# Rebalancing on-chip memory: stage and temporary slot counts, early-only constants moved to the first mixer's pool, merged prompt splits and respaced fill steps

A Trainium2 kernel in Tile, reviewed for correctness before it was run.

## The reference

~~~python
import math
import jax, jax.numpy as jnp
from jax import lax
import numpy as np
D_MODEL = 1024
BATCH = 1
SEQ = 256
DEPTH = 2
DEC_BATCH = 1
DEC_SEQ = 512
PAST_LEN = 128
M_HEADS = 4
M_QK_DIM = 256
M_V_DIM = 256
M_CHUNK = 128
M_IN = 2 * M_HEADS * M_QK_DIM + 2 * M_HEADS * M_V_DIM + 4 * M_HEADS
A_HEADS = 16
A_KV_HEADS = 4
A_GROUP = A_HEADS // A_KV_HEADS
A_HEAD_DIM = 64
WINDOW = 128
A_BLOCK = 128
A_SPAN = A_BLOCK + 2 * WINDOW
A_IN = A_HEADS * A_HEAD_DIM + 2 * A_KV_HEADS * A_HEAD_DIM
NUM_BUCKETS = 32
MAX_DISTANCE = 128
D_FF = 2816
CONV_WIDTH = 3
EPS = 1e-6
N_MIXERS = 2
N_MLSTM_LAYERS = (DEPTH + 1) // 2
N_ATTN_LAYERS = DEPTH // 2
kernel_name = 'hybrid_mlstm_swa_convffn_encoder'
def rmsnorm(x, g):
    xf = x.astype(jnp.float32)
    y = xf * lax.rsqrt(jnp.mean(xf * xf, axis=-1, keepdims=True) + EPS)
    return (y * g.astype(jnp.float32)).astype(x.dtype)
def mlstm_scan(q, k, v, ig, lf):
    B, H, S, DK = q.shape
    DV = v.shape[-1]
    nc = S // M_CHUNK
    chunk = lambda t: jnp.moveaxis(t.reshape(B, H, nc, M_CHUNK, *t.shape[3:]), 2, 0)
    xs = (chunk(q), chunk(k), chunk(v), chunk(ig), chunk(lf))
    tril = jnp.tril(jnp.ones((M_CHUNK, M_CHUNK), dtype=bool))
    def step(carry, inp):
        C, n, m = carry
        qc, kc, vc, igc, lfc = inp
        b = jnp.cumsum(lfc, axis=-1)
        log_d = b[..., :, None] - b[..., None, :] + igc[..., None, :]
        log_d = jnp.where(tril, log_d, -jnp.inf)
        m_inter = b + m[..., None]
        m_t = jnp.maximum(jnp.max(log_d, axis=-1), m_inter)
        s = jnp.einsum('bhtd,bhsd->bhts', qc, kc) * jnp.exp(log_d - m_t[..., None])
        w_inter = jnp.exp(m_inter - m_t)[..., None]
        num = jnp.einsum('bhts,bhse->bhte', s, vc) + w_inter * jnp.einsum('bhtd,bhde->bhte', qc, C)
        den = jnp.sum(s, axis=-1, keepdims=True) + w_inter * jnp.einsum('bhtd,bhd->bht', qc, n)[..., None]
        h = num / jnp.maximum(jnp.abs(den), jnp.exp(-m_t)[..., None])
        b_last = b[..., -1]
        log_w = b_last[..., None] - b + igc
        m_new = jnp.maximum(b_last + m, jnp.max(log_w, axis=-1))
        decay = jnp.exp(b_last + m - m_new)
        w = jnp.exp(log_w - m_new[..., None])
        C_new = decay[..., None, None] * C + jnp.einsum('bhs,bhsd,bhse->bhde', w, kc, vc)
        n_new = decay[..., None] * n + jnp.einsum('bhs,bhsd->bhd', w, kc)
        return (C_new, n_new, m_new), h
    init = (jnp.zeros((B, H, DK, DV), jnp.float32), jnp.zeros((B, H, DK), jnp.float32),
            jnp.zeros((B, H), jnp.float32))
    _, hs = lax.scan(step, init, xs)
    return jnp.moveaxis(hs, 0, 2).reshape(B, H, S, DV)
def mlstm_mixer(h, w_in, b_gate, head_g, w_out):
    B, S, _ = h.shape
    qk = M_HEADS * M_QK_DIM
    vw = M_HEADS * M_V_DIM
    proj = h @ w_in
    q = proj[..., :qk]
    k = proj[..., qk:2 * qk]
    v = proj[..., 2 * qk:2 * qk + vw]
    o = proj[..., 2 * qk + vw:2 * qk + 2 * vw]
    gates = (proj[..., 2 * qk + 2 * vw:] + b_gate).astype(jnp.float32).reshape(B, S, 2, 2, M_HEADS)
    gates = jnp.transpose(gates, (2, 3, 0, 4, 1))
    heads = lambda t, d: jnp.transpose(t.reshape(B, S, M_HEADS, d), (0, 2, 1, 3)).astype(jnp.float32)
    qh = heads(q, M_QK_DIM) * (M_QK_DIM ** -0.5)
    kh = heads(k, M_QK_DIM)
    vh = heads(v, M_V_DIM)
    h_fwd = mlstm_scan(qh, kh, vh, gates[0, 0], jax.nn.log_sigmoid(gates[0, 1]))
    rev = lambda t: jnp.flip(t, axis=2)
    h_bwd = rev(mlstm_scan(rev(qh), rev(kh), rev(vh), rev(gates[1, 0]),
                           rev(jax.nn.log_sigmoid(gates[1, 1]))))
    hs = h_fwd + h_bwd
    hs = hs * lax.rsqrt(jnp.mean(hs * hs, axis=-1, keepdims=True) + EPS) * head_g.astype(jnp.float32)[None, :, None, :]
    hs = jnp.transpose(hs, (0, 2, 1, 3)).reshape(B, S, vw).astype(h.dtype)
    return (hs * jax.nn.sigmoid(o)) @ w_out
def t5_bucket(rel):
    nb = NUM_BUCKETS // 2
    max_exact = nb // 2
    ret = jnp.where(rel > 0, nb, 0)
    n = jnp.abs(rel)
    nf = jnp.maximum(n, 1).astype(jnp.float32)
    large = max_exact + (jnp.log(nf / max_exact) / math.log(MAX_DISTANCE / max_exact)
                         * (nb - max_exact)).astype(jnp.int32)
    large = jnp.minimum(large, nb - 1)
    return ret + jnp.where(n < max_exact, n, large)
def swa_mixer(h, w_in, sink, rel_bias, w_out):
    B, S, _ = h.shape
    qw = A_HEADS * A_HEAD_DIM
    kw = A_KV_HEADS * A_HEAD_DIM
    proj = h @ w_in
    q = proj[..., :qw].reshape(B, S, A_KV_HEADS, A_GROUP, A_HEAD_DIM)
    k = proj[..., qw:qw + kw].reshape(B, S, A_KV_HEADS, A_HEAD_DIM)
    v = proj[..., qw + kw:].reshape(B, S, A_KV_HEADS, A_HEAD_DIM)
    k_pad = jnp.pad(k, ((0, 0), (WINDOW, WINDOW), (0, 0), (0, 0)))
    v_pad = jnp.pad(v, ((0, 0), (WINDOW, WINDOW), (0, 0), (0, 0)))
    a_idx = jnp.arange(A_BLOCK)[:, None]
    c_idx = jnp.arange(A_SPAN)[None, :]
    rel = c_idx - WINDOW - a_idx
    band = jnp.abs(rel) <= WINDOW
    bias = jnp.transpose(rel_bias.astype(jnp.float32)[t5_bucket(rel)], (2, 0, 1))
    bias = bias.reshape(A_KV_HEADS, A_GROUP, A_BLOCK, A_SPAN)
    sink_l = sink.astype(jnp.float32).reshape(1, A_KV_HEADS, A_GROUP, 1, 1)
    scale = A_HEAD_DIM ** -0.5
    def block(i):
        qb = lax.dynamic_slice_in_dim(q, i * A_BLOCK, A_BLOCK, axis=1)
        kb = lax.dynamic_slice_in_dim(k_pad, i * A_BLOCK, A_SPAN, axis=1)
        vb = lax.dynamic_slice_in_dim(v_pad, i * A_BLOCK, A_SPAN, axis=1)
        s = jnp.einsum('bqkgd,bckd->bkgqc', qb, kb).astype(jnp.float32) * scale + bias
        key_pos = i * A_BLOCK - WINDOW + jnp.arange(A_SPAN)
        valid = band & ((key_pos >= 0) & (key_pos < S))[None, :]
        s = jnp.where(valid, s, -jnp.inf)
        m = jnp.maximum(jnp.max(s, axis=-1, keepdims=True), sink_l)
        p = jnp.exp(s - m)
        denom = jnp.sum(p, axis=-1, keepdims=True) + jnp.exp(sink_l - m)
        ob = jnp.einsum('bkgqc,bckd->bqkgd', p / denom, vb.astype(jnp.float32))
        return ob.astype(h.dtype)
    outs = lax.map(block, jnp.arange(S // A_BLOCK))
    outs = jnp.moveaxis(outs, 0, 1).reshape(B, S, qw)
    return outs @ w_out
def conv_ffn(h, w_up, conv_w, conv_b, w_down):
    u = h @ w_up
    u = lax.conv_general_dilated(u, conv_w[:, None, :], window_strides=(1,),
                                 padding=((CONV_WIDTH // 2, CONV_WIDTH // 2),),
                                 dimension_numbers=('NWC', 'WIO', 'NWC'),
                                 feature_group_count=2 * D_FF) + conv_b
    g = u[..., :D_FF]
    val = u[..., D_FF:]
    return (jax.nn.silu(g) * val) @ w_down
def trunk(x, c, adaln_w, adaln_b, norm_g, mlstm_w_in, mlstm_b_gate, mlstm_head_g, mlstm_w_out,
          attn_w_in, attn_sink, attn_w_out, rel_bias, ffn_w_up, ffn_conv_w, ffn_conv_b, ffn_w_down,
          final_g):
    for l in range(DEPTH):
        mod = jax.nn.silu(c) @ adaln_w[l] + adaln_b[l]
        sh1, sc1, g1, sh2, sc2, g2 = [t[:, None, :] for t in jnp.split(mod, 6, axis=-1)]
        h = rmsnorm(x, norm_g[l, 0]) * (1 + sc1) + sh1
        if l % N_MIXERS == 0:
            j = l // N_MIXERS
            y = mlstm_mixer(h, mlstm_w_in[j], mlstm_b_gate[j], mlstm_head_g[j], mlstm_w_out[j])
        else:
            j = l // N_MIXERS
            y = swa_mixer(h, attn_w_in[j], attn_sink[j], rel_bias, attn_w_out[j])
        x = x + g1 * y
        h = rmsnorm(x, norm_g[l, 1]) * (1 + sc2) + sh2
        x = x + g2 * conv_ffn(h, ffn_w_up[l], ffn_conv_w[l], ffn_conv_b[l], ffn_w_down[l])
    return rmsnorm(x, final_g)
def setup_inputs(seed: int = 0) -> dict:
    key = jax.random.key(seed)
    ks = jax.random.split(key, 24)
    nrm = lambda k, shape, s: jax.random.normal(k, shape, jnp.float32) * s
    d = D_MODEL
    ig_bias = nrm(ks[6], (N_MLSTM_LAYERS, 2, 1, M_HEADS), 0.1)
    f_bias = 3.0 + 3.0 * jax.random.uniform(ks[7], (N_MLSTM_LAYERS, 2, 1, M_HEADS), jnp.float32)
    b_gate = jnp.concatenate([ig_bias, f_bias], axis=2).reshape(N_MLSTM_LAYERS, 4 * M_HEADS)
    return {
        'x_prompt': nrm(ks[0], (BATCH, SEQ, d), 1.0),
        'x_sample': nrm(ks[1], (DEC_BATCH, DEC_SEQ, d), 1.0),
        'c_prompt': nrm(ks[2], (BATCH, d), 1.0),
        'c_sample': nrm(ks[3], (DEC_BATCH, d), 1.0),
        'adaln_w': nrm(ks[4], (DEPTH, d, 6 * d), 0.5 * d ** -0.5),
        'adaln_b': nrm(ks[5], (DEPTH, 6 * d), 0.02),
        'norm_g': 1.0 + nrm(ks[8], (DEPTH, 2, d), 0.05),
        'mlstm_w_in': nrm(ks[9], (N_MLSTM_LAYERS, d, M_IN), d ** -0.5),
        'mlstm_b_gate': b_gate,
        'mlstm_head_g': 1.0 + nrm(ks[10], (N_MLSTM_LAYERS, M_HEADS, M_V_DIM), 0.05),
        'mlstm_w_out': nrm(ks[11], (N_MLSTM_LAYERS, M_HEADS * M_V_DIM, d), (M_HEADS * M_V_DIM) ** -0.5),
        'attn_w_in': nrm(ks[12], (N_ATTN_LAYERS, d, A_IN), d ** -0.5),
        'attn_sink': nrm(ks[13], (N_ATTN_LAYERS, A_HEADS), 0.5),
        'attn_w_out': nrm(ks[14], (N_ATTN_LAYERS, A_HEADS * A_HEAD_DIM, d), (A_HEADS * A_HEAD_DIM) ** -0.5),
        'rel_bias': nrm(ks[15], (NUM_BUCKETS, A_HEADS), 0.5),
        'ffn_w_up': nrm(ks[16], (DEPTH, d, 2 * D_FF), d ** -0.5),
        'ffn_conv_w': nrm(ks[17], (DEPTH, CONV_WIDTH, 2 * D_FF), CONV_WIDTH ** -0.5),
        'ffn_conv_b': nrm(ks[18], (DEPTH, 2 * D_FF), 0.02),
        'ffn_w_down': nrm(ks[19], (DEPTH, D_FF, d), D_FF ** -0.5),
        'final_g': 1.0 + nrm(ks[20], (d,), 0.05),
    }
def reference(x_prompt, x_sample, c_prompt, c_sample, adaln_w, adaln_b, norm_g, mlstm_w_in,
              mlstm_b_gate, mlstm_head_g, mlstm_w_out, attn_w_in, attn_sink, attn_w_out, rel_bias,
              ffn_w_up, ffn_conv_w, ffn_conv_b, ffn_w_down, final_g):
    y_prompt = trunk(x_prompt, c_prompt, adaln_w, adaln_b, norm_g, mlstm_w_in, mlstm_b_gate,
                     mlstm_head_g, mlstm_w_out, attn_w_in, attn_sink, attn_w_out, rel_bias,
                     ffn_w_up, ffn_conv_w, ffn_conv_b, ffn_w_down, final_g)
    y_sample = trunk(x_sample, c_sample, adaln_w, adaln_b, norm_g, mlstm_w_in, mlstm_b_gate,
                     mlstm_head_g, mlstm_w_out, attn_w_in, attn_sink, attn_w_out, rel_bias,
                     ffn_w_up, ffn_conv_w, ffn_conv_b, ffn_w_down, final_g)
    return (y_prompt, y_sample)
_drawn_inputs = setup_inputs
def setup_inputs(seed=0):
    import zlib
    import numpy as np
    out = dict(_drawn_inputs(seed))
    spreads = {}
    factors = {'mlstm_head_g': 6.641, 'attn_sink': 40.988, 'rel_bias': 2.807, 'ffn_conv_b': 7.192}
    for name, (base, spread) in spreads.items():
        noise = np.random.default_rng([zlib.crc32(name.encode()), seed]).standard_normal(out[name].shape)
        drawn = base * np.exp(spread * noise) if base else spread * noise
        out[name] = __import__('jax').numpy.asarray(drawn.astype(out[name].dtype))
    for name, factor in factors.items():
        out[name] = (out[name] * factor).astype(out[name].dtype)
    return out
~~~

## The kernel before

This version passed the check below.

Parts that the change does not touch are left out, as marked.

~~~python
from contextlib import ExitStack, contextmanager
from itertools import chain
import numpy as np
import concourse.bacc as bacc
import concourse.bass as bass
import concourse.tile as tile
from concourse import mybir
from concourse.bass_utils import run_bass_kernel_spmd
F32 = mybir.dt.float32
R = mybir.dt.float32r
AF = mybir.ActivationFunctionType
ALU = mybir.AluOpType
P = 128
D = 1024
KC = D // P
T = 768
SEQS = ((256, 768), (0, 256))
SAMPLE, PROMPT = (256, 768, 0), (0, 256, 1)
RANGES = ((256, 512, 0), (512, 768, 0), PROMPT)
H = T // 2
HALVES = ((0, H, None), (H, T, None))
GAP = 4
TG = T + GAP
DEPTH = 2
FF = 2816
FC = FF // P
NPART = FC // 2
EPS = 1e-6
LAG = 3
GROUP = 3
AHEAD = 6
HELD = float("inf")
BIG = 1.0e30
WINDOW = 128
CT = 0
BG = CT + 16
NG = BG + 2
AB = NG + 32
SEL = AB + 96
SOON = SEL + 4
CW = SOON
CB = CW + 264
HG = CB + 88
FG = HG + 8
SK = FG + 8
NCST = SK + 16
ID = 0
MF = ID + P
MB = MF + P
OH = MB + P
NKC = OH + 512
U_MIN = 0
U_MOUT = 16
U_AIN = 20
U_AOUT = 26
U_FFN = 30
N_UNITS = U_FFN + DEPTH * NPART * 3
PAIRED = (0, 4, 1, 5, 2, 6, 3, 7)
# ... lines 59 to 62 left out
class Norm:
# ... lines 64 to 102 left out
    def stages(self):
# ... lines 104 to 109 left out
        else:
            pm = net.pa()
            for b in range(nb):
                for i, sq in enumerate(self.sums):
                    net.mm(pm[:, 2 * b : 2 * b + 2], sq[:, b * P : (b + 1) * P], net.inv, i == 0, i == len(self.sums) - 1)
        r = net.nt.tile([P, nb], F32, tag="nr", name=net.nm("nr"), bufs=3)
        mean = pm[:, : 2 * nb].rearrange("p (b s) -> p b s", s=2)[:, :, 0]
        if self.last:
            nc.scalar.activation(r, mean, AF.Copy, bias=EPS)
        else:
            nc.vector.tensor_scalar(r, mean, EPS, None, ALU.add)
        self.power = nc.gpsimd.tensor_tensor(r, r, net.mhalf[:, :nb], ALU.pow)
        yield self.gap
        def spread():
            pr = net.pa()[:, : self.n]
            for b in range(nb):
                net.mm(pr[:, b * P : (b + 1) * P], r[:, b : b + 1].to_broadcast([P, P]), net.ident, True, True)
            return pr
        pr = spread()
        net.twin = spread() if self.last and self.on_pe == 3 else None
        yield from self.apply(self.x, pr, self.rng)
    def run(self):
# ... lines 132 to 135 left out
class Net:
    def __init__(self, tc, ctx, io):
        self.tc, self.nc, self.io = tc, tc.nc, io
        pool = lambda n, **k: ctx.enter_context(tc.tile_pool(name=n, bufs=1, **k))
        self.cp = pool("consts")
        self.hp = pool("acts")
        self.stg = pool("stage")
        self.big = pool("big")
        self.nt = pool("normtmp")
        self.psp = pool("psum", space=bass.MemoryType.PSUM)
        self.dp = pool("scratch", space=bass.MemoryType.DRAM)
# ... lines 147 to 162 left out
    def advance(self, rng, until=None):
        for p in list(self.pend):
            while p[1] == rng and p[0] != until:
                p[0] = next(p[2], None)
                if p[0] is None:
# ... lines 168 to 174 left out
    def ready(self, rng):
        for p in list(self.pend):
            if p[1][0] < rng[1] and rng[0] < p[1][1]:
                for _ in p[2]:
                    pass
# ... lines 180 to 184 left out
    def banks(self, fixed):
        with self.tc.tile_pool(name="ps", bufs=1, space=bass.MemoryType.PSUM, reuse_waits="tile") as self.pb:
            self.bank = [self.pb.tile([P, 512], F32, name=self.nm("ps")) for _ in range(4)] if fixed else None
            yield
    def ps(self):
        if self.bank is None:
            return self.pb.tile([P, 512], F32, tag="ps", name=self.nm("ps"), bufs=4)
        self.turn += 1
        return self.bank[self.turn % 4]
    def pa(self):
        return self.psp.tile([P, 512], F32, tag="pa", name=self.nm("pa"), bufs=4)
    def slab(self, shape, dt=F32):
        return self.big.tile(shape, dt, tag="slab", name=self.nm("slab"), bufs=6)
    def tmp(self, shape, dt=F32):
        return self.nt.tile(shape, dt, tag="nt", name=self.nm("nt"), bufs=8)
    def cst(self, col, n=1):
        return self.cstt[:, col : col + n]
    def mm(self, out, lhsT, rhs, start, stop):
        self.nc.tensor.matmul(out, lhsT, rhs, start=start, stop=stop)
    def fp_copy_split(self, hi, lo, src, scale=None):
        nc = self.nc
        if scale is None:
            nc.scalar.copy(hi, src)
            return nc.vector.tensor_tensor(lo, src, hi.bitcast(F32), ALU.subtract)
        else:
            nc.scalar.activation(hi, src, AF.Copy, scale=scale)
            return nc.vector.scalar_tensor_tensor(lo, src, scale, hi.bitcast(F32), ALU.mult, ALU.subtract)
    def raw(self, src):
        t = self.stg.tile([P, 1024], F32, tag="raw", name=self.nm("raw"), bufs=5)
        self.nc.sync.dma_start(t, src)
        return t
    def load(self, u, h):
        return self.raw(self.io["w"][u, :, h * 1024 : (h + 1) * 1024])
    def split(self, src):
        hi = self.stg.tile([P, 1024], R, tag="whi", name=self.nm("whi"), bufs=3)
        lo = self.stg.tile([P, 1024], R, tag="wlo", name=self.nm("wlo"), bufs=3)
        self.fp_copy_split(hi, lo, src)
        return hi, lo
    def halves(self, u):
        for h in range(2):
            yield h, self.early.pop((u, h), None) or self.split(self.load(u, h))
    def ahead(self, u, h):
        hi, lo = (self.stg.tile([P, 1024], R, tag=t, name=self.nm(t), bufs=3) for t in ("whi", "wlo"))
        self.early[u, h] = hi, lo
        return self.fp_copy_split(hi, lo, self.load(u, h))
    def step(self, gen, n=1):
        for _ in range(n):
            next(gen, None)
# ... lines 233 to 273 left out
            ps = self.ps()
            o = ps[:, :256]
            for k in range(KC):
                wh, wl = ws[k // 4]
                ah, al = self.hh[:, k, t * P : (t + 1) * P], self.hl[:, k, t * P : (t + 1) * P]
                self.mm(o, ah, wh[:, k % 4], k == 0, False)
                self.mm(o, al, wh[:, k % 4], False, False)
                self.mm(o, ah, wl[:, k % 4], False, k == KC - 1)
            evac(t, o)
    def setup(self):
        nc, io, cp = self.nc, self.io, self.cp
        self.cstt = cp.tile([P, NCST], F32, name="cstt")
        nc.sync.dma_start(self.cstt[:, :SOON], io["cst"][:, :SOON])
        self.kct = cp.tile([P, 3 * P], F32, name="kct")
        nc.sync.dma_start(self.kct[:, :P], io["kc"][:, :P])
        self.ident = self.kct[:, ID : ID + P]
        self.ones = cp.tile([P, P], F32, name="ones")
        nc.vector.memset(self.ones, 1.0)
        self.inv = cp.tile([P, 2], F32, name="inv")
        nc.vector.memset(self.inv, 1.0 / D)
        self.mhalf = cp.tile([P, 8], F32, name="mhalf")
        nc.vector.memset(self.mhalf, -0.5)
        self.silc = cp.tile([P, KC, 32], F32, name="silc")
        nc.vector.memset(self.silc, 0.0)
        nc.scalar.activation(
            self.silc[:, :, 0:2], self.cst(CT, 16).rearrange("p (k s) -> p k s", s=2), AF.Silu
        )
        crow = self.nt.tile([16, P], F32, tag="nt", name="crow0", bufs=8)
        nc.sync.dma_start(crow, io["crow"])
        nc.scalar.activation(crow, crow, AF.Silu)
        rows = self.dp.tile([16, P], F32, name="crows")
        nc.sync.dma_start(rows, crow)
        self.crow = bass.AP(tensor=rows.tensor, offset=rows.offset, ap=[[0, 1], [1024, 2], [1, 1024]])
        self.mod = [cp.tile([P, 48, 2], F32, name=f"mod{l}") for l in range(DEPTH)]
        self.gain = [[cp.tile([P, KC, 2], F32, name=f"gain{l}{i}") for i in range(2)] for l in range(DEPTH)]
        self.zh = self.hp.tile([P, 4, 4, H], R, name="zh")
        self.zl = self.hp.tile([P, 4, 4, H], R, name="zl")
        flat = lambda z: z.rearrange("p a b c -> p (a b c)").rearrange("p (k t) -> p k t", k=KC)
        self.hh, self.hl = flat(self.zh), flat(self.zl)
    def load_x(self, src, ranges=RANGES, xt=None):
        xt = xt or [self.slab([P, 4, T]) for _ in range(2)]
        for c0, c1, _ in ranges:
            for i in range(2):
                self.nc.sync.dma_start(xt[i][:, :, c0:c1], src[:, 4 * i : 4 * i + 4, c0:c1])
        return xt
    def save_x(self, xt, dst, rng):
        c0, c1, _ = rng
        for i in range(2):
            self.nc.sync.dma_start(dst[:, 4 * i : 4 * i + 4, c0:c1], xt[i][:, :, c0:c1])
    def warm(self, o, n):
        for _ in range(n):
            self.mm(o[:, :P], self.ones, self.ones, True, True)
    def adaln_g(self, l, grp):
        nc = self.nc
        fetch = lambda k: self.raw(
            self.io["adaln_w"][l, k * P : (k + 1) * P, grp * 1024 : (grp + 1) * 1024]
        )
        part = [fetch(0), fetch(1)]
        yield
        ps = self.ps()
        for k in range(0, KC, 2):
            with self.tc.manual_schedule(engines={mybir.EngineType.PE}):
                for z in (1, 0):
                    for g in range(4):
                        self.mm(
                            ps[32 * g : 32 * g + 32, :256], self.silc[:, k + z, :],
                            part[z][:, g * 256 : (g + 1) * 256], k + 1 - z == 0, k + 1 - z == KC - 1,
                        )
            if k < KC - 2:
                part = [fetch(k + 2), fetch(k + 3)]
                yield
                yield
        sb = self.stg.tile([P, 2, P], F32, tag="raw", name=self.nm("sb"), bufs=5)
        nc.vector.tensor_copy(sb[:, 0], ps[:, :P])
        nc.scalar.copy(sb[:, 1], ps[:, P : 2 * P])
        yield
        pt = self.ps()[:, : 2 * P]
        for b in range(2):
            nc.tensor.transpose(pt[:, b * P : (b + 1) * P], sb[:, b], self.ident)
        src = pt.rearrange("p (b g s) -> p g b s", b=2, g=4)
        dst = self.mod[l][:, grp * 8 : (grp + 1) * 8, :].rearrange("p (g b) s -> p g b s", g=4)
        ab = self.cst(AB + 48 * l + 8 * grp, 8).rearrange("p (g b) -> p g b", g=4)
# ... lines 356 to 361 left out
                    self.gain[l][i][:, :, s], self.mod[l][:, grp * 8 : (grp + 1) * 8, s], 1.0,
                    self.cst(NG + (2 * l + i) * 8, 8), ALU.add, ALU.mult,
                )
    def adaln_v(self, columns, pool):
        nc = self.nc
        stt = nc.vector.scalar_tensor_tensor
        row = pool.tile([P, 2, 1024], F32, name="crow")
        with self.tc.issue_after(self.loaded.ins):
            nc.sync.dma_start(row, self.crow.to_broadcast([P, 2, 1024]))
        junk = pool.tile([P, 1024], F32, name="junk")
        fetch = lambda i: self.raw(self.io["adaln_t"][columns[i]])
        nxt = fetch(0)
        yield
        for i, at in enumerate(columns):
            w, nxt = nxt, fetch(i + 1) if i + 1 < len(columns) else None
            l, j = divmod(at, 48)
            mod = self.mod[l]
            with ExitStack() as order:
                if i == 0:
                    order.enter_context(self.tc.issue_after(self.opened.ins))
                for s in range(2):
                    nc.vector.tensor_tensor_reduce(
                        out=junk, in0=w, in1=row[:, s], scale=1.0, scalar=self.cst(AB + 48 * l + j),
                        op0=ALU.mult, op1=ALU.add, accum_out=mod[:, j, s : s + 1],
                    )
# ... lines 387 to 394 left out
    def modulated(self, l, i):
        nc = self.nc
        def apply(x, pr, rng):
            c0, c1, q = rng
            for c in range(KC):
                t = self.tmp([P, c1 - c0])
                sh = self.mod[l][:, 24 * i + c, q : q + 1]
                nc.vector.scalar_tensor_tensor(t, x(c), self.gain[l][i][:, c, q : q + 1], pr, ALU.mult, ALU.mult)
# ... lines 403 to 407 left out
    def output(self, x, pr, rng):
        nc = self.nc
        end = rng is RANGES[-1]
        if rng is not RANGES[1]:
            side = self.tmp([P, rng[1] - rng[0]])
            nc.scalar.copy(side, self.twin if end else pr)
        for c in range(KC):
            turn = c in ((2, 5), (), (2, 5))[2 if end else rng is RANGES[1]]
            with ExitStack() as order:
                if rng is RANGES[1] and c > 3:
                    for ins in self.ends:
                        order.enter_context(self.tc.issue_after(ins))
# ... lines 420 to 422 left out
                else:
                    nc.vector.scalar_tensor_tensor(x(c), x(c), self.cst(FG + c), pr, ALU.mult, ALU.mult)
            queue = nc.scalar if end and c in (1, 2, 5, 7) else nc.sync
            queue.dma_start(self.io["y"][:, c, rng[0] : rng[1]], x(c))
            if rng is RANGES[1] and c == 1:
                yield 1.95
            elif c % 2:
# ... lines 430 to 486 left out
    def mlstm(self, pool):
        nc, io = self.nc, self.io
        T6 = T // P
        G = 36
        A = self.slab([P, 4, T])
        B = self.slab([P, 4, T])
# ... lines 493 to 507 left out
        md = self.dp.tile([G, T], F32, name="mrows")
# ... lines 509 to 526 left out
        aT = pool.tile([P, T6, G], F32, name="aT")
        eT = pool.tile([P, T6, G], F32, name="eT")
        def columns(src, dst):
            pt = self.pa()[:, : T6 * G]
            for t in range(T6):
                nc.tensor.transpose(pt[:, t * G : (t + 1) * G], src[:, t * P : (t + 1) * P], self.ident[0:G, 0:G])
            nc.vector.tensor_copy(dst, pt.rearrange("p (t g) -> p t g", g=G))
        hsT = [self.slab([P, 4, T]) for _ in range(2)]
        closing = []
        def maxima(h, mb):
            for d in range(2):
                r = d * 32 + h
                nc.sync.dma_start(mb[:, d], md[r : r + 1, :].to_broadcast([P, T]))
        def close(h, hq, ss, t0, t1, s0, s1):
            for ti in range(t0, t1):
                hs = hq[ti - t0]
                nc.scalar.activation(hs, hs, AF.Copy, scale=ss[:, ti : ti + 1])
            for c in range(2):
                pt = self.pa()
                for ti in range(t0, t1):
                    nc.tensor.transpose(
                        pt[:, (ti - t0) * P : (ti - t0 + 1) * P], hq[ti - t0][:, c * P : (c + 1) * P], self.ident
                    )
                ch = 2 * h + c
# ... lines 551 to 553 left out
        for h in range(4):
# ... lines 555 to 564 left out
            while now:
# ... lines 566 to 568 left out
                for q in range(2):
# ... lines 570 to 573 left out
                    if h:
                        self.step(self.fill)
                now = next(todo, None)
                if h:
                    self.step(self.fillp)
            qt, kt = qk
            def values():
# ... lines 581 to 583 left out
                def evac(t, o):
                    low = self.fp_copy_split(v[:, 0, t, :256], v[:, 1, t, :256], o)
                    if h == 0 and t == 2:
                        self.third = low
                    if t % 2 == 0 or (h and t != 5):
                        self.step(self.fill)
                    if h and t % 2:
                        self.step(self.fillp)
                self.gemmN(U_MIN + 3 * h + 2, evac, None if h else (decay, lambda: maxima(0, mb)))
                return v
            if h == 0:
                v = values()
                columns(a, aT)
            pts = {}
            for q, (s0, s1) in enumerate(SEQS):
                n = (s1 - s0) // P
                for j in range(n):
                    kj = s0 // P + j
                    ks = slice(kj * P, (kj + 1) * P)
                    S = self.pa()[:, : s1 - s0]
                    for c in range(2):
                        self.mm(S, kt[:, 0, c, ks], qt[:, 0, c, s0:s1], c == 0, False)
                        self.mm(S, kt[:, 0, c, ks], qt[:, 1, c, s0:s1], False, False)
                        self.mm(S, kt[:, 1, c, ks], qt[:, 0, c, s0:s1], False, c == 1)
                    w = (n + 1) * P
                    nb = (j + 1) * P
                    E = pool.tile([P, 640], F32, tag="E", name=self.nm("E"), bufs=2)
                    ab = aT[:, kj, 32 + h : 33 + h]
                    af = aT[:, kj, h : h + 1]
                    act = nc.scalar.activation
                    for d, base in ((1, j * P), (0, nb)):
                        mask = self.kct[:, (MF, MB)[d] : (MF, MB)[d] + P]
                        if h:
                            nc.gpsimd.tensor_tensor(E[:, base : base + P], mb[:, d, ks], mask, ALU.add)
                        else:
                            nc.vector.scalar_tensor_tensor(
                                E[:, base : base + P], mb[:, d, ks], (af, ab)[d], mask, ALU.subtract, ALU.max
                            )
                    if j:
                        act(E[:, : j * P], mb[:, 1, s0 : s0 + j * P], AF.Exp, bias=ab, scale=-1.0)
                    if h:
                        act(E[:, j * P : nb], E[:, j * P : nb], AF.Exp, bias=ab, scale=-1.0)
                        act(E[:, nb : nb + P], E[:, nb : nb + P], AF.Exp, bias=af, scale=-1.0)
                    else:
                        act(E[:, j * P : nb + P], E[:, j * P : nb + P], AF.Exp, scale=-1.0)
                    if j < n - 1:
                        act(E[:, nb + P : w], mb[:, 0, (kj + 1) * P : s1], AF.Exp, bias=af, scale=-1.0)
                    nc.vector.tensor_tensor(E[:, :nb], S[:, :nb], E[:, :nb], ALU.mult)
                    nc.vector.tensor_tensor(E[:, nb:w], S[:, j * P :], E[:, nb:w], ALU.mult)
                    if q == 0:
                        t = [pool.tile([P, 640], R, tag="PT", name=self.nm("PT"), bufs=8) for _ in range(2)]
                        self.fp_copy_split(t[0][:, :w], t[1][:, :w], E[:, :w])
                        pts[q, j, 0] = [x[:, nb:w] for x in t]
                        pts[q, j, 1] = [x[:, :nb] for x in t]
                    else:
                        for d, cols in ((0, slice(nb, w)), (1, slice(0, nb))):
                            m = cols.stop - cols.start
                            pts[q, j, d] = [self.tmp([P, m], R) for _ in range(2)]
                            self.fp_copy_split(*pts[q, j, d], E[:, cols])
            if h:
                v = values()
            if h == 0:
                with self.tc.issue_after(self.third.ins):
                    nc.vector.tensor_tensor(F, F, M, ALU.add)
                nc.scalar.activation(F, F, AF.Exp, scale=-1.0)
                columns(F, eT)
            if h:
                for c in range(2):
                    self.ahead(U_MIN + (3 * h + 3, 12)[h == 3], c)
            if h < 3:
                soon = self.slab([P, 4, T])
                maxima(h + 1, soon)
            if h % 2 == 0:
                nc.gpsimd.memset(hsT[h // 2][:, 0, 0:1], 0.0)
            ss = pool.tile([P, T6], F32, tag="ss", name=self.nm("ss"), bufs=2)
            for q, (s0, s1) in enumerate(SEQS):
                n = (s1 - s0) // P
                self.step(self.fillp, 2 if h else 0)
                hq = []
                for i in range(n):
                    ti = s0 // P + i
                    hs = mb[:, 2 + ti // 3, ti % 3 * 256 : ti % 3 * 256 + 256]
                    hq.append(hs)
                    dn = pool.tile([P, 2], F32, tag="dn", name=self.nm("dn"), bufs=4)
                    out = []
                    for d in range(2):
                        o = self.pa()[:, :258]
                        js = range(0, i + 1) if d == 0 else range(i, n)
                        for j in js:
                            ph, pl = pts[q, j, d]
                            c0 = (i - j) * P if d == 0 else i * P
                            tj = s0 // P + j
                            self.mm(o, ph[:, c0 : c0 + P], v[:, 0, tj], j == js[0], False)
                            self.mm(o, ph[:, c0 : c0 + P], v[:, 1, tj], False, False)
                            self.mm(o, pl[:, c0 : c0 + P], v[:, 0, tj], False, j == js[-1])
                        nc.scalar.activation(dn[:, d : d + 1], o[:, 256:257], AF.Abs)
                        out.append(o)
                    em = eT[:, ti, h:36:32]
                    nc.vector.tensor_tensor(dn, dn, em, ALU.max)
                    nc.vector.reciprocal(dn, dn)
                    nc.scalar.activation(hs, out[0][:, :256], AF.Copy, scale=dn[:, 0:1])
                    nc.vector.scalar_tensor_tensor(hs, out[1][:, :256], dn[:, 1:2], hs, ALU.mult, ALU.add)
                    sq = pool.tile([P, 256], F32, tag="sq", name=self.nm("sq"), bufs=1)
                    nc.scalar.activation(sq, hs, AF.Square, accum_out=ss[:, ti : ti + 1])
                t0, t1 = s0 // P, s1 // P
                while closing:
                    closing.pop()()
                nc.vector.tensor_scalar(ss[:, t0:t1], ss[:, t0:t1], 1.0 / 256.0, EPS, ALU.mult, ALU.add)
                nc.gpsimd.tensor_tensor(ss[:, t0:t1], ss[:, t0:t1], self.mhalf[:, : t1 - t0], ALU.pow)
                closing.append(lambda *a, h=h, hq=hq, ss=ss, t0=t0, t1=t1, s0=s0, s1=s1: close(h, hq, ss, t0, t1, s0, s1))
        ho = [self.slab([P, 2, 2, T], R) for _ in range(4)]
        for u in range(4):
            for c, w in self.halves(U_MIN + 12 + u):
                ch = 2 * u + c
                for q, (s0, s1) in enumerate(SEQS):
                    o = self.gemmT(w, q)
                    while closing:
                        closing.pop()()
                    self.step(self.fill)
                    sg = pool.tile([P, s1 - s0], F32, tag="E", name=self.nm("sg"), bufs=2)
                    nc.scalar.activation(sg, o, AF.Sigmoid)
                    nc.gpsimd.tensor_tensor(sg, sg, hsT[ch // 4][:, ch % 4, s0:s1], ALU.mult)
                    self.fp_copy_split(ho[u][:, 0, c, s0:s1], ho[u][:, 1, c, s0:s1], sg)
        return lambda k, s0, s1: (ho[k // 2][:, 0, k % 2, s0:s1], ho[k // 2][:, 1, k % 2, s0:s1])
    def opening(self, pool, sinks):
        nc, io = self.nc, self.io
        tt, stt = nc.vector.tensor_tensor, nc.vector.scalar_tensor_tensor
        act = nc.scalar.activation
        eng = mybir.EngineType
        r0, r1, r2 = RANGES
        S0, S1 = SEQS[0]
        xt = self.xt
        x = lambda c: xt[c // 4][:, c % 4]
        hold = [self.slab([P, 3, 2, 512]) for _ in range(4)]
        raw = lambda: self.stg.tile([P, 1024], F32, tag="raw", name=self.nm("raw"), bufs=5)
        rows = []
        def fetch(i):
            for j in range(4):
                n = 4 * i + j
                t = hold[n // 3][:, n % 3] if n < 12 else raw().rearrange("p (k m) -> p k m", k=2)
                nc.sync.dma_start(t, io["adaln_h"][i, :, 2 * j : 2 * j + 2])
                rows.append(t)
        with self.tc.manual_schedule(engines={eng.SP}):
            self.load_x(io["x"], RANGES[1:2], xt)
            fetch(0)
            narrow = raw()[:, : 16 * KC]
            nc.sync.dma_start(narrow, io["wg"])
            raws = [self.load(U_MIN, h) for h in range(2)]
            for i in range(1, 4):
                fetch(i)
            self.load_x(io["x"], RANGES[2:], xt)
            keys = self.load(U_MIN + 1, 0)
            nc.sync.dma_start(self.kct[:, P:], io["kc"][:, P : 3 * P])
            self.loaded = nc.sync.dma_start(self.cstt[:, SOON:], io["cst"][:, SOON:])
        hi, lo = ([self.stg.tile([P, 1024], R, tag=t, name=self.nm(t), bufs=3) for _ in range(3)] for t in ("whi", "wlo"))
        for t in hi[0], lo[0]:
            nc.gpsimd.memset(t.bitcast(F32), 0.0)
        cut = lambda t: t.rearrange("p (k m) -> p k m", m=P)
        kw = [[cut(pool.tile([P, n], R, tag="PT", name=self.nm("PT"), bufs=8)) for n in (640, 384)] for _ in range(2)]
        def weight(z, i, c):
            if i == 3:
                return kw[z][c // 5][:, c % 5]
# ... lines 746 to 755 left out
        def sample(i, c, *za):
            for z, a in za or ((0, 0), (1, 0), (0, 1)):
                mm(z, i, a, c, S0, S1, 0, c == KC - 1 and (z, a) == (0, 1))
        def prompt(i, c):
            for z, a in ((0, 0), (1, 0), (0, 1)):
                mm(z, i, a, c, 0, S0, 1, c == KC - 1 and a == 1)
        shift = lambda c, q: self.mod[0][:, c, q : q + 1]
        gain = lambda c, q: self.gain[0][0][:, c, q : q + 1]
# ... lines 764 to 767 left out
        def squares(rng):
            for c in range(KC):
                sq = self.tmp([P, 256])
                act(sq, x(c)[:, rng[0] : rng[1]], AF.Square)
                if c:
                    tt(half[rng], half[rng], sq, ALU.add)
                else:
                    half[rng] = sq
        def total(rng):
            pm = self.pa()
# ... lines 778 to 780 left out
        def power(rng):
            r = half[rng, "r"] = self.nt.tile([P, 2], F32, tag="nr", name=self.nm("nr"), bufs=3)
# ... lines 783 to 785 left out
        def spread(rng):
            for b in range(2):
                o = pr[:, rng[0] - S0 + b * P : rng[0] - S0 + (b + 1) * P]
                self.mm(o, half[rng, "r"][:, b : b + 1].to_broadcast([P, P]), self.ident, True, True)
        def modulation(i, js):
            for j in js:
                for z in range(2):
                    for g in range(2):
                        r = 32 * (2 * z + g)
                        nc.tensor.matmul(
                            sums[r : r + 32, :256], self.silc[:, 2 * j + z, :], rows[4 * i + j][:, z, 256 * g : 256 * g + 256],
                            start=j == 0, stop=j == 3, skip_group_check=True,
                        )
        sides = {}
        def out(i):
            sides[i] = [self.tmp([P, P]) for _ in range(2)]
            nc.vector.tensor_copy(sides[i][0], sums[:, :P])
            nc.scalar.copy(sides[i][1], sums[:, P : 2 * P])
# ... lines 804 to 816 left out
        def early(c):
            act(self.hh[:, c, S0:S1], x(c)[:, S0:S1], AF.Identity, scale=gain(c, 0), bias=shift(c, 0))
            t = pool.tile([P, 640], F32, tag="E", name=self.nm("E"), bufs=2)[:, : S1 - S0]
# ... lines 820 to 948 left out
    def swa(self, pool):
        nc, io = self.nc, self.io
        self.turn = 3
        oh = pool.tile([33, 512], F32, tag="t", name="oh", bufs=4)
        nc.sync.dma_start(oh, io["kc"][0:33, OH : OH + 512])
        rb = pool.tile([33, 16], F32, name="rb")
# ... lines 955 to 989 left out
        bs = pool.tile([16, 512], F32, tag="t", name="bs", bufs=4)
        nc.scalar.activation(bs, pb, AF.Copy, scale=-1.0)
        nsk = pool.tile([P, 16], F32, name="nsk")
        nc.vector.tensor_scalar(nsk, self.cst(SK, 16), -1.0, None, ALU.mult)
        bd = self.dp.tile([16, 512], F32, name="brow")
        nc.sync.dma_start(bd, bs)
        v = pool.tile([P, T // P, 256], F32, name="vn")
# ... lines 997 to 1038 left out
        def scores(b):
            j, kv = b.j, b.j // 2
            if j not in bias:
                bias[j] = []
                for e in range(2):
                    bt = pool.tile([P, 384], F32, tag="bt", name=self.nm("bt"), bufs=3)
# ... lines 1045 to 1052 left out
            K = b.K
            b.t = t = pool.tile([P, 2, 386], F32, tag="t", name=self.nm("t"), bufs=4)
            nc.scalar.copy(t[:, :, K : K + 1], nsk[:, 2 * j : 2 * j + 2].unsqueeze(2))
            st = pool.tile([P, 6], F32, tag="st", name=self.nm("st"), bufs=6)
            low, sm, rd = (st[:, 2 * z : 2 * z + 2] for z in range(3))
            for e in range(2):
                S = self.pa()[:, :K]
# ... lines 1060 to 1074 left out
        def flip(b):
            b.pt = pool.tile([P, 2, 384], F32, tag="pt", name=self.nm("pt"), bufs=5)
# ... lines 1077 to 1129 left out
    def combined(self, l, i, pool):
        nc = self.nc
        one = lambda dt: pool.tile([P, H], dt, tag="bq", name=self.nm("bq"), bufs=8)
# ... lines 1133 to 1145 left out
        dsh = pool.tile([P, 4], F32, name="dsh")
# ... lines 1147 to 1226 left out
    def pair(self, pool, u, bank, rows, rest=False, behind=None):
# ... lines 1228 to 1237 left out
        s1h, s1l = (pool.tile([P, 512], R, tag=t, name=self.nm(t), bufs=1) for t in ("s1h", "s1l"))
# ... lines 1239 to 1281 left out
    def head(self, u0, last_tile, pool, urows, mark, early):
# ... lines 1283 to 1286 left out
        s1 = [
            [pool.tile([P, 512], R, tag=t, name=self.nm(t), bufs=1) for t in ("s1h", "s1l")],
# ... lines 1289 to 1310 left out
        def split(src, to=None):
            hi, lo = to or (self.stg.tile([P, 1024], R, tag=t, name=self.nm(t), bufs=3) for t in ("whi", "wlo"))
# ... lines 1313 to 1405 left out
    def ffn(self, l, xt, pool, last_tile, apply, keep=None):
# ... lines 1407 to 1425 left out
        def product(yrow, g):
            for j in range(2):
                y = yrow[:, 2 + j]
                nc.gpsimd.tensor_tensor(y, y, yrow[:, j], ALU.mult)
                self.fp_copy_split(g[:, 0, j], g[:, 1, j], y)
        def up(p):
            urow = urows[0] if p == 0 else urows[1]
            fixed = lambda i: self.bank[i][:, :H]
            if p == 0:
                eng = mybir.EngineType
                self.ready(HALVES[0])
                with self.tc.manual_schedule(engines={eng.PE, eng.Activation, eng.DVE}):
# ... lines 1438 to 1440 left out
            for i in range(2):
                if p:
                    rows = [urow[:, 2 * i + j] for j in range(2)]
                    with ExitStack() as order:
                        for ins in behind[2 * i :] if p == 1 else ():
                            order.enter_context(self.tc.issue_after(ins))
                        other = p == i == 1
                        bank = lambda j: self.pa()[:, :H] if j == 1 and other else fixed(j)
                        self.pair(pool, u0 + 3 * p + i, bank, rows, p == 1, held.pop() if held else None)
                for j in range(2):
# ... lines 1451 to 1462 left out
        def down(p, g):
            ws = (w for _, w in self.halves(u0 + 3 * p + 2))
            chunk = lambda w, i: [t[:, 512 * i : 512 * (i + 1)] for t in w]
            def tile(w, c, rng, more=False):
                s0, s1, _ = rng
                alone = keep is None and p == NPART - 1
                o = (self.ps() if more and (c % 2 or alone) else self.pa())[:, : s1 - s0]
                cs = slice(c % 4 * P, (c % 4 + 1) * P)
                for i in range(2):
                    wh, wl = chunk(w, i)
# ... lines 1473 to 1484 left out
            for rng in RANGES:
                final = keep is None and rng is RANGES[-1]
                norm = Norm(
                    self, xt, rng, apply, 3 if final else 4 if keep is None and rng is RANGES[1] else 2, final,
                    wait=0.0 if keep is None or rng is RANGES[-1] else 1.3,
                )
                for c in range(KC):
                    done = tile(ws[c // 4], c, rng, keep is None or rng is not RANGES[-1])
                    norm.square(c)
                    if final and c >= KC - 2:
                        self.ends.append(done.ins)
                    if final and c == KC - 1:
                        norm.sums = [norm.sums[i] for i in (1, 2, 0, 3)]
                        norm.begin(1)
# ... lines 1499 to 1503 left out
        for p in range(NPART):
            g = up(p)
            if prev is not None:
                down(*prev)
            prev = (p, g)
        down(*prev)
    def run(self):
        tc = self.tc
        self.xt = self.load_x(self.io["x"], RANGES[:1])
        self.setup()
        with self.banks(False), tc.tile_pool(name="mlstm", bufs=1) as pool:
            act = self.first(pool)
        xs = self.dp.tile([P, KC, T], F32, name="xs")
        for l in range(DEPTH):
            with self.banks(True):
                if l == 1:
                    with tc.tile_pool(name="swa", bufs=1, reuse_waits="tile") as pool:
                        act = self.swa(pool)
                self.block(l, act, xs)
        self.advance(RANGES[-1])
        for rng in RANGES:
            self.ready(rng)
    def block(self, l, act, xs):
        with self.tc.tile_pool(name="ffn", bufs=1, reuse_waits="tile") as pool:
            self.yh = pool.tile([P, 2, 4, H], R, name="yh")
            self.yl = pool.tile([P, 2, 4, H], R, name="yl")
            xt = self.load_x((self.io["x"], xs)[l])
            last_tile = self.out_proj((U_MOUT, U_AOUT)[l], act, xt, l, self.combined(l, 1, pool))
            next(last_tile)
            self.ffn(l, xt, pool, last_tile, (self.modulated(1, 0), self.output)[l], (xs, None)[l])
    def first(self, pool):
        turned = range(40, 48)
        self.fillp = chain(*(self.adaln_g(0, grp) for grp in range(2, 5)))
        self.fill = self.adaln_v([*range(48, 64), *turned, *range(64, 96)], pool)
        act = self.mlstm(pool)
        for _ in chain(self.fillp, self.fill):
            pass
        return act
def _colpack(a):
    a = a.reshape(a.shape[:-1] + (-1, P))
    return np.moveaxis(a, -1, 0).reshape(P, -1)
def _unit_T(w):
# ... lines 1546 to 1559 left out
def _shape_constants():
    kc = np.zeros((P, NKC), np.float32)
    kc[:, ID : ID + P] = np.eye(P, dtype=np.float32)
    s = np.arange(P)[:, None]
    t = np.arange(P)[None, :]
    kc[:, MF : MF + P] = np.where(s > t, BIG, 0.0)
    kc[:, MB : MB + P] = np.where(s < t, BIG, 0.0)
    b = _buckets()
    kc[b, OH + 510 - np.arange(511)] = 1.0
    rel = 255 - np.arange(511)
    kc[32, OH : OH + 511] = np.where(np.abs(rel) > WINDOW, -BIG, 0.0)
    return kc
def _pack(inp):
    arr = {}
# ... lines 1574 to 1593 left out
    arr["cst"] = cst
    arr["kc"] = _shape_constants()
    w = np.empty((N_UNITS, P, 2048), np.float32)
    wi = inp["mlstm_w_in"][0]
# ... lines 1598 to 1626 left out
def build(arr):
    from contextlib import ExitStack
    nc = bacc.Bacc("TRN2", target_bir_lowering=False, num_devices=1, dynamic_dma_scratch_size=1024)
    io = {
        n: nc.dram_tensor(f"in_{n}_dram", a.shape, mybir.dt.from_np(a.dtype), kind="ExternalInput").ap()
        for n, a in arr.items()
    }
    io["y"] = nc.dram_tensor("out_0_dram", (P, KC, T), F32, kind="ExternalOutput").ap()
# ... lines 1635 to 1647 left out
~~~

## The change

The change deepens the weight staging ring from five to six 4 KiB tiles so that loads run further ahead. It pays for this by moving the masks, the ones tile and the padded silu(c) tile into the pool that lives only during the mLSTM, halving the reduction's throwaway output, folding `sq` into the shared temporaries, and cutting those from eight to seven. The prompt's probability tile is now split into hi and lo once per key block, with both directions sliced from it, so four temporaries replace eight. The adaLN fill steps in the numerator loop are spread over the query blocks.

~~~diff
--- before.py
+++ after.py
@@ -195,9 +195,9 @@
         return self.psp.tile([P, 512], F32, tag="pa", name=self.nm("pa"), bufs=4)
     def slab(self, shape, dt=F32):
         return self.big.tile(shape, dt, tag="slab", name=self.nm("slab"), bufs=6)
     def tmp(self, shape, dt=F32):
-        return self.nt.tile(shape, dt, tag="nt", name=self.nm("nt"), bufs=8)
+        return self.nt.tile(shape, dt, tag="nt", name=self.nm("nt"), bufs=7)
     def cst(self, col, n=1):
         return self.cstt[:, col : col + n]
     def mm(self, out, lhsT, rhs, start, stop):
         self.nc.tensor.matmul(out, lhsT, rhs, start=start, stop=stop)
@@ -209,9 +209,9 @@
         else:
             nc.scalar.activation(hi, src, AF.Copy, scale=scale)
             return nc.vector.scalar_tensor_tensor(lo, src, scale, hi.bitcast(F32), ALU.mult, ALU.subtract)
     def raw(self, src):
-        t = self.stg.tile([P, 1024], F32, tag="raw", name=self.nm("raw"), bufs=5)
+        t = self.stg.tile([P, 1024], F32, tag="raw", name=self.nm("raw"), bufs=6)
         self.nc.sync.dma_start(t, src)
         return t
     def load(self, u, h):
         return self.raw(self.io["w"][u, :, h * 1024 : (h + 1) * 1024])
@@ -279,27 +279,27 @@
                 self.mm(o, ah, wh[:, k % 4], k == 0, False)
                 self.mm(o, al, wh[:, k % 4], False, False)
                 self.mm(o, ah, wl[:, k % 4], False, k == KC - 1)
             evac(t, o)
-    def setup(self):
+    def setup(self, pool):
         nc, io, cp = self.nc, self.io, self.cp
         self.cstt = cp.tile([P, NCST], F32, name="cstt")
         nc.sync.dma_start(self.cstt[:, :SOON], io["cst"][:, :SOON])
-        self.kct = cp.tile([P, 3 * P], F32, name="kct")
-        nc.sync.dma_start(self.kct[:, :P], io["kc"][:, :P])
-        self.ident = self.kct[:, ID : ID + P]
-        self.ones = cp.tile([P, P], F32, name="ones")
+        self.ident = cp.tile([P, P], F32, name="ident")
+        nc.sync.dma_start(self.ident, io["kc"][:, :P])
+        self.masks = pool.tile([P, 2 * P], F32, name="masks")
+        self.ones = pool.tile([P, P], F32, name="ones")
         nc.vector.memset(self.ones, 1.0)
         self.inv = cp.tile([P, 2], F32, name="inv")
         nc.vector.memset(self.inv, 1.0 / D)
         self.mhalf = cp.tile([P, 8], F32, name="mhalf")
         nc.vector.memset(self.mhalf, -0.5)
-        self.silc = cp.tile([P, KC, 32], F32, name="silc")
+        self.silc = pool.tile([P, KC, 32], F32, name="silc")
         nc.vector.memset(self.silc, 0.0)
         nc.scalar.activation(
             self.silc[:, :, 0:2], self.cst(CT, 16).rearrange("p (k s) -> p k s", s=2), AF.Silu
         )
-        crow = self.nt.tile([16, P], F32, tag="nt", name="crow0", bufs=8)
+        crow = self.nt.tile([16, P], F32, tag="nt", name="crow0", bufs=7)
         nc.sync.dma_start(crow, io["crow"])
         nc.scalar.activation(crow, crow, AF.Silu)
         rows = self.dp.tile([16, P], F32, name="crows")
         nc.sync.dma_start(rows, crow)
@@ -342,9 +342,9 @@
             if k < KC - 2:
                 part = [fetch(k + 2), fetch(k + 3)]
                 yield
                 yield
-        sb = self.stg.tile([P, 2, P], F32, tag="raw", name=self.nm("sb"), bufs=5)
+        sb = self.stg.tile([P, 2, P], F32, tag="raw", name=self.nm("sb"), bufs=6)
         nc.vector.tensor_copy(sb[:, 0], ps[:, :P])
         nc.scalar.copy(sb[:, 1], ps[:, P : 2 * P])
         yield
         pt = self.ps()[:, : 2 * P]
@@ -367,9 +367,9 @@
         stt = nc.vector.scalar_tensor_tensor
         row = pool.tile([P, 2, 1024], F32, name="crow")
         with self.tc.issue_after(self.loaded.ins):
             nc.sync.dma_start(row, self.crow.to_broadcast([P, 2, 1024]))
-        junk = pool.tile([P, 1024], F32, name="junk")
+        junk = pool.tile([P, 1024], mybir.dt.bfloat16, name="junk")
         fetch = lambda i: self.raw(self.io["adaln_t"][columns[i]])
         nxt = fetch(0)
         yield
         for i, at in enumerate(columns):
@@ -611,9 +611,9 @@
                     ab = aT[:, kj, 32 + h : 33 + h]
                     af = aT[:, kj, h : h + 1]
                     act = nc.scalar.activation
                     for d, base in ((1, j * P), (0, nb)):
-                        mask = self.kct[:, (MF, MB)[d] : (MF, MB)[d] + P]
+                        mask = self.masks[:, d * P : (d + 1) * P]
                         if h:
                             nc.gpsimd.tensor_tensor(E[:, base : base + P], mb[:, d, ks], mask, ALU.add)
                         else:
                             nc.vector.scalar_tensor_tensor(
@@ -631,16 +631,13 @@
                     nc.vector.tensor_tensor(E[:, :nb], S[:, :nb], E[:, :nb], ALU.mult)
                     nc.vector.tensor_tensor(E[:, nb:w], S[:, j * P :], E[:, nb:w], ALU.mult)
                     if q == 0:
                         t = [pool.tile([P, 640], R, tag="PT", name=self.nm("PT"), bufs=8) for _ in range(2)]
-                        self.fp_copy_split(t[0][:, :w], t[1][:, :w], E[:, :w])
-                        pts[q, j, 0] = [x[:, nb:w] for x in t]
-                        pts[q, j, 1] = [x[:, :nb] for x in t]
                     else:
-                        for d, cols in ((0, slice(nb, w)), (1, slice(0, nb))):
-                            m = cols.stop - cols.start
-                            pts[q, j, d] = [self.tmp([P, m], R) for _ in range(2)]
-                            self.fp_copy_split(*pts[q, j, d], E[:, cols])
+                        t = [self.tmp([P, w], R) for _ in range(2)]
+                    self.fp_copy_split(t[0][:, :w], t[1][:, :w], E[:, :w])
+                    pts[q, j, 0] = [x[:, nb:w] for x in t]
+                    pts[q, j, 1] = [x[:, :nb] for x in t]
             if h:
                 v = values()
             if h == 0:
                 with self.tc.issue_after(self.third.ins):
@@ -657,11 +654,12 @@
                 nc.gpsimd.memset(hsT[h // 2][:, 0, 0:1], 0.0)
             ss = pool.tile([P, T6], F32, tag="ss", name=self.nm("ss"), bufs=2)
             for q, (s0, s1) in enumerate(SEQS):
                 n = (s1 - s0) // P
-                self.step(self.fillp, 2 if h else 0)
                 hq = []
                 for i in range(n):
+                    if h and i in (0, n // 2):
+                        self.step(self.fillp)
                     ti = s0 // P + i
                     hs = mb[:, 2 + ti // 3, ti % 3 * 256 : ti % 3 * 256 + 256]
                     hq.append(hs)
                     dn = pool.tile([P, 2], F32, tag="dn", name=self.nm("dn"), bufs=4)
@@ -682,9 +680,9 @@
                     nc.vector.tensor_tensor(dn, dn, em, ALU.max)
                     nc.vector.reciprocal(dn, dn)
                     nc.scalar.activation(hs, out[0][:, :256], AF.Copy, scale=dn[:, 0:1])
                     nc.vector.scalar_tensor_tensor(hs, out[1][:, :256], dn[:, 1:2], hs, ALU.mult, ALU.add)
-                    sq = pool.tile([P, 256], F32, tag="sq", name=self.nm("sq"), bufs=1)
+                    sq = self.tmp([P, 256])
                     nc.scalar.activation(sq, hs, AF.Square, accum_out=ss[:, ti : ti + 1])
                 t0, t1 = s0 // P, s1 // P
                 while closing:
                     closing.pop()()
@@ -714,9 +712,9 @@
         S0, S1 = SEQS[0]
         xt = self.xt
         x = lambda c: xt[c // 4][:, c % 4]
         hold = [self.slab([P, 3, 2, 512]) for _ in range(4)]
-        raw = lambda: self.stg.tile([P, 1024], F32, tag="raw", name=self.nm("raw"), bufs=5)
+        raw = lambda: self.stg.tile([P, 1024], F32, tag="raw", name=self.nm("raw"), bufs=6)
         rows = []
         def fetch(i):
             for j in range(4):
                 n = 4 * i + j
@@ -732,9 +730,9 @@
             for i in range(1, 4):
                 fetch(i)
             self.load_x(io["x"], RANGES[2:], xt)
             keys = self.load(U_MIN + 1, 0)
-            nc.sync.dma_start(self.kct[:, P:], io["kc"][:, P : 3 * P])
+            nc.sync.dma_start(self.masks, io["kc"][:, P : 3 * P])
             self.loaded = nc.sync.dma_start(self.cstt[:, SOON:], io["cst"][:, SOON:])
         hi, lo = ([self.stg.tile([P, 1024], R, tag=t, name=self.nm(t), bufs=3) for _ in range(3)] for t in ("whi", "wlo"))
         for t in hi[0], lo[0]:
             nc.gpsimd.memset(t.bitcast(F32), 0.0)
@@ -1509,10 +1507,10 @@
         down(*prev)
     def run(self):
         tc = self.tc
         self.xt = self.load_x(self.io["x"], RANGES[:1])
-        self.setup()
         with self.banks(False), tc.tile_pool(name="mlstm", bufs=1) as pool:
+            self.setup(pool)
             act = self.first(pool)
         xs = self.dp.tile([P, KC, T], F32, name="xs")
         for l in range(DEPTH):
             with self.banks(True):
~~~

## The check

The check is the build for the chip, then a run in the instruction-level simulator with its race detector on. The run must end, and the outputs must be finite and agree with the reference within bounds. The ways it can end:

A. it passes
B. a data race: two accesses to the same memory (SBUF, PSUM or DRAM) that nothing orders, a PSUM bank conflict among them
C. a semaphore race: a wait that different increments can meet, or an increment or clear that is not ordered with a wait and can change what the wait sees
D. deadlock or hang: instructions wait on each other for ever, whether the build finds the cycle, the simulator stops, or the run times out
E. NaN or inf turns up in an output or on the way
F. wrong values: finite, but they differ from the reference by more than the check allows
G. a read of memory that was never written or still holds another tile's data, or an access out of bounds
H. the build refuses the kernel: no space, an operand or instruction that the hardware rules do not allow, or a check of the builder such as low-precision accumulation
I. the chip stops the program with an error

## The review, before the run

**Space.** Outside the mLSTM, `raw` adds 4096 B per partition. Shrinking `kct` to `ident` returns 1024, `ones` 512 and `silc` 1024. One `nt` slot returns 1536 if the slot was already 384 floats wide. That sum is exactly zero.

Inside the mLSTM, the three moved tiles cost their 2560 B again. `junk` returns 2048 and `sq` 1024, leaving 512 B less than before. The 384-wide assumption rests on Norm or other temporaries of width `H` in lines not shown. If the old maximum was 256 floats, the FFN phase would grow by 4 KiB. The exact balance makes the former much likelier.

**Slots of `nt`, seven.** In the mLSTM the prompt has n = 2, with two tiles per j, so four are live from the scores to the numerators. The old code held eight, which filled the tag. Each `sq = self.tmp([P, 256])` is written by one ACT instruction and never read, so three remaining slots suffice. The `sq` tiles of head h come before the `pts` of head h+1 in tag order, so no cycle closes.

In the opening, the halves, two `sides` and one square come to at most five.

In the last FFN, a Norm with argument 4 seems to keep up to five sums. One `side` from the previous range and a transient bring that to seven. If the next range's squares start before those sums are reduced, the scheduler can still run the ready reduction. This is tight and partly hidden.

**Lifetime of the moved tiles.** `self.setup(pool)` runs before `self.first(pool)`, inside the pool.
- `silc` is read by `modulation` and `adaln_g`. `first` drains both generators before the pool closes.
- `masks` is read only in the score loop, after its load in `opening`.
- `ones` is read by `warm`, whose callers are not shown. A call from the attention or FFN phase would touch a tile of a closed pool.
- `ident`, `inv` and `mhalf` stay in the constants pool, which is necessary because Norm uses them later.

**Indices.** `masks[:, d*P:(d+1)*P]` gives MF for d = 0 and MB for d = 1, matching the load of columns P to 3P. With w = 384, the slices `x[:, nb:w]` and `x[:, :nb]` equal the old `cols`. The offsets `(i - j) * P` and `i * P` still fit, and the arithmetic is unchanged.

**Fill steps.** Previously each q took two steps for h > 0. Now i in (0, 2) for n = 4 and i in (0, 1) for n = 2 also give two, and h = 0 gives none. The generator order is unchanged. Its weights are fetched two steps earlier and its `ps` slot does not compete with the numerator's `pa`. A sixth `raw` slot only loosens waits, and all visible `raw` sites agree on six.

**bf16 `junk`.** Only `accum_out`, in fp32 `mod`, is used. The Trainium skill page "VectorE: DVE Perf Modes" gives fp32 internal compute, so narrowing the unused stream should not touch the sum. Two risks remain. The builder may apply its low-precision check to the elementwise output, or the simulator may reduce the rounded products. The latter would put an error of about 1e-4 into `mod`, in a kernel that splits operands to keep fp32 accuracy.

**Races.** Every moved buffer is a tracked tile. The `sq` write over an old `pts` slot waits for the PE readers. PSUM allocation and evacuation are unchanged, and there are no hand-made semaphores.

**Least trusted.** The bf16 output of `tensor_tensor_reduce`, then unseen callers of `warm`, then seven `nt` slots at the last FFN's norms.

Chances: A 70%, B 1%, C 1%, D 7%, E 1%, F 5%, G 5%, H 9%, I 1%.

Forecast: A.

## The result

The version passed the check. It also gave the right result on a Trainium2 chip.

## Which parts matter

Each of these was run through the same check:

- the change without its part at lines 199 to 213 (from `return self.nt.tile(shape, dt, tag="nt", name=self.nm("nt"), bufs=8)`) of the kernel before: was refused by the build ("AssertionError: In a pool, same tags must have the same bufs, align_bytes and offset, but bufs 5 != 6 or align_bytes 32 != 32 or offset None != None for raw /   line 505, in mlstm: self.opening(pool, (gates, keep(qt0, 0, 0), keep(qt0, 0, 1), keep(kt0, 1, 0))) /   line 729, in opening: raws = [self.load(U_MIN, h) for h in range(2)]")
- the change without its part at lines 301 to 346 (from `crow = self.nt.tile([16, P], F32, tag="nt", name="crow0", bufs=8)`) of the kernel before: was refused by the build ("AssertionError: In a pool, same tags must have the same bufs, align_bytes and offset, but bufs 7 != 8 or align_bytes 32 != 32 or offset None != None for nt /   line 505, in mlstm: self.opening(pool, (gates, keep(qt0, 0, 0), keep(qt0, 0, 1), keep(kt0, 1, 0))) /   line 840, in opening: squares(r0)")

## Why

**Slot counts must agree at every site.** The two runs with a part left out decide this point. With `tmp` and `raw` left at 8 and 5, the build stopped at `raws = [self.load(U_MIN, h) for h in range(2)]` with "bufs 5 != 6". With the `crow0` and `sb` edits left out, it stopped at `squares(r0)` with "bufs 7 != 8", because `crow0` had already asked for 8. These runs show only that the edits must travel together. They do not show that six and seven slots are enough; the pass of the full change shows that.

**Seven `nt` slots in the mLSTM.** For the prompt, n = 2, so `t = [self.tmp([P, w], R) for _ in range(2)]` makes four tiles per head. They stay live until the prompt's numerators. The old code made 2 key blocks × 2 directions × 2 halves = eight, which filled the old tag. With seven slots, three are left for `sq = self.tmp([P, 256])`. No instruction reads `sq`, so each one frees its slot when its own `Square` activation ends. Had the old eight-tile split been kept beside seven slots, the live tiles would have exceeded the tag (not run).

**Slices of the merged tile.** For j = 0, `nb` = 128 and `w` = 384; for j = 1, `nb` = 256 and `w` = 384. Forward offsets `(i - j) * P` stay inside `x[:, nb:w]`. Backward offsets `i * P`, with i ≤ j, stay inside `x[:, :nb]`. The split is elementwise, so splitting once and slicing gives the same numbers.

**Masks.** The load copies columns P to 3P into `self.masks`, so `masks[:, d * P : (d + 1) * P]` is MF for d = 0 and MB for d = 1. Keeping the old offsets MF = 128 and MB = 256 on the new tile would have taken the wrong mask for d = 0 and left the tile for d = 1 (not run).

**Lifetimes.** `self.setup(pool)` now runs inside the pool. `silc` is read by `modulation`, in the opening, and by `adaln_g`, and `first` exhausts `self.fillp` and `self.fill` before the pool closes. `ident`, `inv` and `mhalf` stay in `cp`, which they must, since `Norm` reads them in the later layers. `ones` is read by `warm`, whose callers are not shown; the check, which covers reads of memory that still holds another tile's data, raised nothing.

**Space.** Outside the mLSTM, the sixth `raw` slot costs 4096 B per partition. The moved constants return 1024 + 512 + 1024 B, and one `nt` slot of 384 floats returns 1536 B, which balances exactly. Inside the mLSTM, the moved tiles cost 2560 B while `junk` and `sq` return 3072 B. The build found room. Whether the old `nt` slot was already 384 floats wide is not settled by the runs.

**bf16 `junk`.** Only `accum_out`, an fp32 slice of `mod`, is used later. The builder accepted the narrow output and the results stayed within bounds, in the simulator and on the chip. The evidence does not say whether the sum is taken before or after the products are rounded, only that any error is small enough.

**Fill steps.** `i in (0, n // 2)` gives two steps for n = 4 and two for n = 2, as before, and none for h = 0. Tile orders the tiles involved, so the new spacing changes timing but no data dependency.

## On a chip

The simulator alone leaves open how the silicon rounds the sum in `tensor_tensor_reduce` when its elementwise output is bf16. The stated right result on a Trainium2 chip shows only that any such error stayed within bounds for the run made; nothing shown speaks of speed or of other inputs.

## The review in hindsight

The forecast was right. The deciding steps were the count of four live prompt tiles plus an unread `sq` against seven slots, the byte balance of the moved constants, and the check that `first` drains both generators before the pool closes. The suspicion placed first, the bf16 `junk`, was kept at a low chance. Its figure of "about 1e-4" was an estimate that no run tests.

Two small flaws remain. "Its weights are fetched two steps earlier" is true only of the later pairs: `adaln_g` yields once after `fetch(0)` and `fetch(1)`, then twice after each later fetch. Tile's ordering makes this harmless. The review also confirmed that the `raw` sites agree on six without saying the same of `nt`. There `crow0` and `tmp` must agree on seven, and one of the runs shows that the build refuses a mismatch.

## What to carry to other kernels

When a tag's slot count changes, change it at every site that names the tag: the build refuses a pool whose sites disagree, as both partial runs showed. Then count the tiles that are live at once against the new number, and count a tile that nothing reads as held until its own write has finished. When a constant moves to a shorter-lived pool, list every reader, generators included, and check that all of them finish before the pool closes.
